# A change to a kernel

A Trainium2 kernel in raw Bass. Each change is traced through the code before it is run; then its result is given, and at the end why.

## The inputs

From the reference program:

~~~python
D_MODEL = 2048
BATCH = 1
SEQ = 256
DEPTH = 1
CHUNK = 64
EPS = 1e-6
NEG_INF = -1e30
D_MIX = D_MODEL
DIFF_WIDTH = D_MIX // 2
GMLP_WIDTH = D_MIX - DIFF_WIDTH
DIFF_HEADS = 8
DIFF_QK_DIM = DIFF_WIDTH // DIFF_HEADS // 2
DIFF_V_DIM = 2 * DIFF_QK_DIM
ROPE_DIMS = DIFF_QK_DIM // 4
ROPE_THETA = 500000.0
Q_BLOCK = 128
GMLP_GROUPS = 8
GMLP_GROUP_CH = GMLP_WIDTH // GMLP_GROUPS
GMLP_LEN = 128
Q_COLS = DIFF_HEADS * 2 * DIFF_QK_DIM
K_COLS = DIFF_HEADS * 2 * DIFF_QK_DIM
V_COLS = DIFF_HEADS * DIFF_V_DIM
U_COLS = GMLP_WIDTH
Z_COLS = GMLP_WIDTH
IN_COLS = Q_COLS + K_COLS + V_COLS + U_COLS + Z_COLS
PEER_HEADS = 8
PEER_N_KEYS = 128
PEER_N_EXPERTS = PEER_N_KEYS * PEER_N_KEYS
PEER_QUERY_DIM = 256
PEER_HALF = PEER_QUERY_DIM // 2
PEER_TOPK = 16
PEER_TOKEN_BLOCK = 128
kernel_name = "hymba_diffattn_gmlp_peer_block"
_drawn_inputs = setup_inputs
def setup_inputs(seed: int = 0) -> dict:
    key = jax.random.key(seed)
    ks = jax.random.split(key, 20)
    f32 = jnp.float32
    nrm = lambda k, shape, s: jax.random.normal(k, shape, f32) * s
    gain = lambda k, shape: 1.0 + 0.02 * jax.random.normal(k, shape, f32)
    return {
        "x": jax.random.normal(ks[0], (BATCH, SEQ, D_MODEL), f32),
        "mix_norm_g": gain(ks[1], (DEPTH, D_MODEL)),
        "w_in": nrm(ks[2], (DEPTH, D_MODEL, IN_COLS), D_MODEL ** -0.5),
        "lambda_q1": nrm(ks[3], (DEPTH, DIFF_QK_DIM), 0.1),
        "lambda_k1": nrm(ks[4], (DEPTH, DIFF_QK_DIM), 0.1),
        "lambda_q2": nrm(ks[5], (DEPTH, DIFF_QK_DIM), 0.1),
        "lambda_k2": nrm(ks[6], (DEPTH, DIFF_QK_DIM), 0.1),
        "subln_g": gain(ks[7], (DEPTH, DIFF_V_DIM)),
        "gmlp_z_norm_g": gain(ks[8], (DEPTH, GMLP_WIDTH)),
        "gmlp_w_s": nrm(ks[9], (DEPTH, GMLP_GROUPS, GMLP_LEN, GMLP_LEN), GMLP_LEN ** -0.5),
        "gmlp_b_s": gain(ks[10], (DEPTH, GMLP_GROUPS, GMLP_LEN)),
        "gmlp_out_g": gain(ks[11], (DEPTH, GMLP_WIDTH)),
        "w_out": nrm(ks[12], (DEPTH, D_MIX, D_MODEL), D_MIX ** -0.5),
        "ffn_norm_g": gain(ks[13], (DEPTH, D_MODEL)),
        "peer_w_q": nrm(ks[14], (DEPTH, D_MODEL, PEER_HEADS * PEER_QUERY_DIM), D_MODEL ** -0.5),
        "peer_sub_keys": nrm(ks[15], (DEPTH, PEER_HEADS, 2, PEER_N_KEYS, PEER_HALF), PEER_HALF ** -0.5),
        "peer_u": nrm(ks[16], (DEPTH, PEER_N_EXPERTS, D_MODEL), D_MODEL ** -0.5),
        "peer_v": nrm(ks[17], (DEPTH, PEER_N_EXPERTS, D_MODEL), 0.3),
        "final_norm_g": gain(ks[18], (D_MODEL,)),
    }
def setup_inputs(seed=0):
    import zlib
    import numpy as np
    out = dict(_drawn_inputs(seed))
    spreads = {}
    factors = {'lambda_q1': 3.294,
     'lambda_q2': 64.0,
     'subln_g': 12.623,
     'gmlp_z_norm_g': 21.557,
     'gmlp_b_s': 18.962,
     'gmlp_out_g': 10.647,
     'ffn_norm_g': 11.407,
     'final_norm_g': 8.046}
    for name, (base, spread) in spreads.items():
        noise = np.random.default_rng([zlib.crc32(name.encode()), seed]).standard_normal(out[name].shape)
        drawn = base * np.exp(spread * noise) if base else spread * noise
        out[name] = __import__('jax').numpy.asarray(drawn.astype(out[name].dtype))
    for name, factor in factors.items():
        out[name] = (out[name] * factor).astype(out[name].dtype)
    return out
~~~

## The kernel

This version passes the check below. Parts that the changes do not touch are left out, as marked.

~~~python
import math
import numpy as np
import concourse.bass as bass
from concourse import mybir
from contextlib import ExitStack
FP32 = mybir.dt.float32
FP32R = mybir.dt.float32r
U32 = mybir.dt.uint32
ALU = mybir.AluOpType
ACT = mybir.ActivationFunctionType
AX = mybir.AxisListType
P = 128
T, D = 256, 2048
TT = T // P
KT = D // P
HALF = D // 2
BANK = 512
HEADS, QK, VD = 8, 64, 128
# ... lines 19 to 27 left out
UNIT = 1024
N_PROJ, N_OUT, N_WQ = 5 * KT, 2 * KT, 2 * HC
OUT0 = N_PROJ
WQ0 = OUT0 + N_OUT
WQ_END = WQ0 + N_WQ
RAW_SLOTS, HI_SLOTS, LO_SLOTS = 4, 4, 2
# ... lines 34 to 39 left out
NS = 64
ND = T - NS
PICKS = PH * TOPK
COPIES = P // NS
NG = PICKS // COPIES
ROW_SLOTS, MORE_SLOTS = 4, 6
TMP_ROWS = 4
S0 = ND - P
# ... lines 48 to 65 left out
QUERY_BESIDE = range(WQ0 + 11, WQ_END, 2)
# ... lines 67 to 123 left out
SHIFT_AT = (246, 248)
# ... lines 125 to 137 left out
def hybrid_peer_block(nc, x, w_in, w_out, wq_t, keys_t, u_t, peer_u, peer_v, ws_t, bs_t, gain_t, ffn_gain, z_gain,
                      final_gain, lambdas, rope, out):
    ctx = ExitStack()
    with ctx:
        base = (nc.sbuf_base + 63) // 64 * 64
        def at(name, off, shape, dt=FP32):
            return nc.alloc_sbuf_tensor_at(name, shape, dt, offset=base + off)
        def sem(name):
            return ctx.enter_context(nc.semaphore(name))
        KB = 1024
# ... lines 148 to 156 left out
        XS = at("XS", 72 * KB, [P, TT, D])
# ... lines 158 to 190 left out
        RAW = at("RAW", 144 * KB, [P, RAW_SLOTS, UNIT])
        LO = at("LO", 160 * KB, [P, LO_SLOTS, UNIT], FP32R)
# ... lines 193 to 196 left out
        HI = at("HI", 168 * KB, [P, HI_SLOTS, UNIT], FP32R)
        X4 = at("X4", 184 * KB, [P, D])
        ACC4 = at("ACC4", 184 * KB, [P, D])
        FGAIN = at("FGAIN", 192 * KB, [P, D])
        PICKED = [at("PICKED0", 192 * KB, [P, HALF]), at("PICKED1", 196 * KB, [P, HALF]), at("PICKED2", 96 * KB, [P, HALF]),
                  at("PICKED3", 100 * KB, [P, HALF]), at("PICKED4", 104 * KB, [P, HALF]), at("PICKED5", 108 * KB, [P, HALF])]
        ONE = at("ONE", 104 * KB, [P, 2, 2, TOKB, NKEYS])
        off = [200 * KB]
        def small(name, shape, dt=FP32):
            n = 4 * int(np.prod(shape[1:]))
            t = at(name, off[0], shape, dt)
            off[0] += (n + 31) // 32 * 32
            return t
        W0 = at("W0", off[0], [P, 2, 2 * ND], FP32R)
        EG = small("EG", [P, 3, ND])
        off[0] = 200 * KB + 16 * ND
        PK4 = small("PK4", [P, 3, NG], U32)
        W1 = at("W1", XT0, [P, 2, 2 * ND], FP32R)
        W2 = at("W2", XT0 + 16 * ND, [P, 2, 2 * ND], FP32R)
        WHL = [W0, W1, W2]
        IDENT = small("IDENT", [P, P])
        IOTA = small("IOTA", [P, NKEYS])
        GT = small("GT", [P, 3, KT])
        BS = small("BS", [P, GROUPS])
        SS = small("SS", [P, 12])
        GS = small("GS", [P, 2, 3, TT, GROUPS])
        LAM = small("LAM", [P, 8])
        NB = small("NB", [P, 2, 2])
        LS = small("LS", [P, 2, 2])
        RL = small("RL", [P, 2, 2])
        GM = small("GM", [P, 3, PH])
        TMP = small("TMP", [P, ND])
# ... lines 229 to 235 stand in the diff
        hi_ready, used = sem("hi_ready"), sem("used")
        lo_ready = [sem(f"lo_ready{i}") for i in range(LO_SLOTS)]
        x_ready, small_ready = [sem(f"x_ready{i}") for i in range(2)], sem("small_ready")
        late_ready, sq_ready, inv_ready, xs_last = sem("late_ready"), sem("sq_ready"), sem("inv_ready"), sem("xs_last")
        gain_ready, row_scales = sem("gain_ready"), sem("row_scales")
        consts = sem("consts")
        dve_chain = sem("dve_chain")
        sums0 = sem("sums0")
        warm = sem("warm")
        bank_done = sem("bank_done")
        sums = sem("sums")
        means = sem("means")
        roots = sem("roots")
        rows_ready = sem("rows_ready")
        tr_done, tr_hi, tr_lo = sem("tr_done"), sem("tr_hi"), sem("tr_lo")
        evac = sem("evac")
        z_ready, sz_done, sz_read = sem("z_ready"), sem("sz_done"), sem("sz_read")
        z_gelu = sem("z_gelu")
        roped, qk_tr, qk_out = sem("roped"), sem("qk_tr"), sem("qk_out")
        scored, maxed, exped = sem("scored"), sem("maxed"), sem("exped")
        lam_sums, lam_exp, mixed_probs = sem("lam_sums"), sem("lam_exp"), sem("mixed_probs")
        first_heads, heads_ready, z_squares, junk_free = sem("first_heads"), sem("heads_ready"), sem("z_squares"), sem("junk_free")
        at_done, at_out, pv_done, pv_out = sem("at_done"), sem("at_out"), sem("pv_done"), sem("pv_out")
        x1_ready, x1_saved, x1_back = sem("x1_ready"), sem("x1_saved"), sem("x1_back")
        tile_out = sem("tile_out")
        keys_ready = [sem(f"keys_ready{i}") for i in range(4)]
        cleared = sem("cleared")
        sc_done, sc_out = sem("sc_done"), sem("sc_out")
        best_ready, gexp = sem("best_ready"), sem("gexp")
        picks, picks_tr, picks_out = sem("picks"), sem("picks_tr"), sem("picks_out")
        ring_ready = [sem(f"ring_ready{i}") for i in range(RING)]
        v_ready = [sem(f"v_ready{i}") for i in range(V_RING)]
        top_ready, low_dve, low_pool = sem("top_ready"), sem("low_dve"), sem("low_pool")
        top_used, low_used = sem("top_used"), sem("low_used")
# ... lines 270 to 276 stand in the diff
        halves, dots, dots_gelu = sem("halves"), sem("dots"), sem("dots_gelu")
        w_hi, w_lo, a_done, b_done = sem("w_hi"), sem("w_lo"), sem("a_done"), sem("b_done")
        shifted, rows_in = sem("shifted"), sem("rows_in")
        b_added, out_added = sem("b_added"), sem("out_added")
        scaled, act_scaled, gained = sem("scaled"), sem("act_scaled"), sem("gained")
        fg_ready, fin, stored = sem("fg_ready"), sem("fin"), sem("stored")
        v_view = peer_v.rearrange("(e j) d -> e j d", j=NKEYS)
        def raw_of(n):
            return RING_RAW[:, U_PLACE[n % RING], :] if n < N_U else V_RAW[:, V_PLACE[(n - N_U) % V_RING], :]
        def low_of(n):
            return RING_LO[:, U_PLACE[n % RING], :] if n < N_U else V_LO[:, V_PLACE[(n - N_U) % V_RING], :]
        def pair_of(ring, v):
            return ring[:, V_PLACE[v % V_RING]:V_PLACE[v % V_RING] + 2, :]
        def weights_of(v):
            j = unit_of(v)[0]
            return WHL[j // 2 % W_PAIRS][:, j % 2]
        def landing(n):
            return ring_ready[n % RING] if n < N_U else v_ready[(n - N_U) % V_RING]
        def landings(n):
            return n // RING + 1 if n < N_U else (n - N_U) // V_RING + 1
        block = ctx.enter_context(nc.Block())
        @block.sync
        def _(sp):
            def former(slot, count):
                sp.wait_ge(lo_ready[slot % 2], count)
            def load(slot, src):
                sp.dma_start(RAW[:, slot, :], src).then_inc(raw_ready[slot], 16)
            sp.dma_start(X[:, 1, 0:HALF], x[P:T, 0:HALF]).then_inc(x_ready[0], 16)
# ... lines 305 to 318 left out
            for g in range(2):
                load_rows(w_out, OUT0 + g * KT, g * UNIT)
            with sp.Fori(0, N_WQ // 4) as i:
                for r in range(4):
                    former(r, i * 2 + ((WQ0 + r) // 2 - 1))
                    load(r, wq_t[bass.ds(i * 2 + r // 2, 1), :, (r % 2) * UNIT:(r % 2 + 1) * UNIT]
                         .rearrange("a p n -> p (a n)"))
            for n in range(N_U + N_V):
                v = n - N_U
                if n < RAW_SLOTS:
                    m = WQ_END - RAW_SLOTS + n
                    sp.wait_ge(lo_ready[m % 2], m // 2 + 1)
                elif n < SHARED:
                    sp.wait_ge(used, WQ_END - SHARED + n + 1)
# ... lines 333 to 340 left out
                if n < N_U:
                    j, half = divmod(n, 2)
                    src = u_t[j, :, half * UNIT:(half + 1) * UNIT]
                else:
                    j, half = unit_of(v)
                    src = v_view[:, j, half * UNIT:(half + 1) * UNIT]
                sp.dma_start(raw_of(n), src).then_inc(landing(n), 16)
            stores = [(0, slice(HALF, HALF + BANK), fin, 1), (0, slice(HALF + BANK, D), fin, 2), (0, slice(0, HALF), act_scaled, 1),
                      (1, slice(HALF, D), fin, 4)]
            for tt, cols, done, count in stores:
                sp.wait_ge(done, count)
                sp.dma_start(out[tt * P:(tt + 1) * P, cols], X1R[:, tt, cols]).then_inc(stored, 16)
            sp.wait_ge(stored, 16 * (len(stores) + 1))
        @block.gpsimd
        def _(pool):
            nc.gpsimd.memset(IDENT[:], 0.0).then_inc(consts, 1)
            nc.gpsimd.iota(IOTA[:], [[1, NKEYS]], base=0, channel_multiplier=0,
                           allow_small_or_imprecise_dtypes=True).then_inc(consts, 1)
            pool.wait_ge(consts, 2)
            nc.gpsimd.affine_select(out=IDENT[:], in_=IDENT[:], compare_op=ALU.not_equal, fill=1.0, base=0,
                                    pattern=[[-1, P]], channel_multiplier=1).then_inc(consts, 1)
            pool.wait_ge(used, 4)
            pool.dma_start(ROPE[:], rope).then_inc(small_ready, 16)
            pool.dma_start(LAMV[:].rearrange("p a b -> p (a b)"), lambdas.broadcast_to([P, 4 * QK])).then_inc(small_ready, 16)
            pool.wait_ge(used, 10)
            pool.dma_start(WST[:], ws_t).then_inc(late_ready, 16)
            pool.dma_start(BS[:], bs_t).then_inc(late_ready, 16)
            pool.wait_ge(used, 16)
            pool.dma_start(ZG[:], z_gain.broadcast_to([P, HALF])).then_inc(late_ready, 16)
            pool.wait_ge(late_ready, 16 * 3)
            pool.wait_ge(consts, 3)
            nc.gpsimd.memset(WST[CHUNK:P, :, 0:CHUNK], 0.0).then_inc(consts, 1)
            pool.wait_ge(consts, 4)
            for n in range(BESIDE0 + 1, BESIDE1, 2):
                pool.wait_ge(hi_ready, n + 1)
# ... lines 376 to 408 stand in the diff
                nc.gpsimd.tensor_tensor(LO[:, n % 2, :], RAW[:, n % 4, :], HI[:, n % 4, :].bitcast(FP32),
                                        ALU.subtract).then_inc(lo_ready[n % 2], 1)
                if n == WQ0 + 11:
                    keys(2)
                if n == WQ0 + 17:
# ... lines 414 to 420 stand in the diff
                nc.gpsimd.tensor_tensor(low_of(n), raw_of(n), HI[:, n % HI_SLOTS, :].bitcast(FP32), ALU.subtract)\
                    .then_inc(low_pool, 1)
            def gather(k):
                dot, g, half = half_of(k)
                table = peer_u if dot else peer_v
                slot = row_slot(k)
                if ROW_SLOTS <= k < MORE_FROM:
                    pool.wait_ge(halves, k - ROW_SLOTS + 1)
                elif k >= MORE_FROM + MORE_SLOTS - ROW_SLOTS:
                    pool.wait_ge(halves, k - MORE_SLOTS + 1)
                elif k >= ROW_SLOTS:
                    pool.wait_ge(g_done, N_BATCH)
                pool.indirect_dma_start(PICKED[slot][:], None,
                                        table.rearrange("e (a c) -> (e a) c", a=2),
                                        bass.IndirectOffsetOnAxis(PK4[:, half, g:g + 1], 0))\
                    .then_inc(row_ready[slot], 16)
            for j in range(NKEYS):
                if by_pool(2 * j + 5):
                    pool.wait_ge(low_dve, LOW_COUNT[2 * j + 4])
                    low(2 * j + 5)
                if j == ROWS_SAVED_AT:
                    pool.wait_ge(spk, 1)
                    pool.dma_start(spk_dram, SPK[S0:P, :, :]).then_inc(spk_saved, 16)
                if j == ROWS_BACK_AT:
                    pool.wait_ge(spk_saved, 16)
                    for r in range(COPIES):
                        pool.dma_start(PK4[r * NS:(r + 1) * NS, :, :], spk_dram[:, :, r * NG:(r + 1) * NG]).then_inc(spk_back, 16)
                    pool.wait_ge(spk_back, 16 * COPIES)
# ... lines 449 to 456 left out
            late += [(FG[:, c * BANK:(c + 1) * BANK], final_gain[:, c * BANK:(c + 1) * BANK].broadcast_to([P, BANK]), fg_ready)
# ... lines 458 to 465 left out
            for half in range(2):
                cols = slice(half * HALF, (half + 1) * HALF)
                nc.gpsimd.tensor_tensor(X1R[NS:P, 1, cols], X1R[NS:P, 1, cols], ACC4[NS:P, cols], ALU.add).then_inc(rows_in, 1)
            for half in range(2):
                cols = slice(half * HALF, (half + 1) * HALF)
                pool.wait_ge(shifted, half + 1)
                pool.wait_ge(rows_in, half + 1)
                nc.gpsimd.tensor_tensor(X1R[NS:P, 1, cols], X1R[NS:P, 1, cols], OTHER[NS:P, cols], ALU.add).then_inc(rows_in, 1)
            pool.wait_ge(rows_in, 4)
            pool.wait_ge(fg_ready, 16 * D // BANK)
            for cols, count in ((slice(0, HALF), 3), (slice(HALF, HALF + BANK), 5)):
                for tt in (1, 0):
                    pool.wait_ge(out_added, count + 1 - tt)
                    nc.gpsimd.tensor_tensor(XG[:, tt, cols], X1R[:, tt, cols], FG[:, cols], ALU.mult).then_inc(gained, 1)
        @block.scalar
        def _(act):
            def hi_part(slot):
                nc.scalar.activation(HI[:, slot, :], RAW[:, slot, :], ACT.Copy).then_inc(hi_ready, 1)
            def hi(n):
                act.wait_ge(raw_ready[n % 4], 16 * (n // RAW_SLOTS + 1))
                if n >= HI_SLOTS:
                    act.wait_ge(used, n - (HI_SLOTS - 1))
# ... lines 488 to 515 left out
            def copy_out(g):
                act.wait_ge(row_scales, 1)
                for tt in range(TT):
                    for c in range(2):
                        act.wait_ge(used, KT * (g + 1))
# ... lines 521 to 596 left out
            for n in range(OUT0 + 4, OUT0 + 7):
# ... lines 598 to 602 left out
            for n in range(OUT0 + 7, OUT0 + 10):
# ... lines 604 to 606 left out
            for n in range(OUT0 + 10, WQ0 + 2):
                hi(n)
                if n in (OUT0 + KT + 8, OUT0 + KT + 10):
                    tt = (n - OUT0 - KT - 8) // 2
# ... lines 611 to 621 left out
            nc.scalar.activation(XS[:, 1, HALF:D], X[:, 1, HALF:D], ACT.Copy, scale=SS[:, 9:10]).then_inc(xs_last, 1)
            for kp in range(KT // 2):
                transposed_hi(kp, kp, 16 + kp + 1, 1)
            hi(WQ0 + 2)
            hi(WQ0 + 3)
# ... lines 627 to 631 left out
            for m in range(4, N_WQ):
                hi(WQ0 + m)
                if m >= 9 and m % 4 == 1:
                    pair_scores_out((m - 9) // 4)
            def top(n):
                act.wait_ge(landing(n), 16 * landings(n))
                if n < HI_SLOTS:
                    act.wait_ge(used, WQ_END - HI_SLOTS + n + 1)
# ... lines 640 to 642 left out
                nc.scalar.activation(HI[:, n % HI_SLOTS, :], raw_of(n), ACT.Copy).then_inc(top_ready, 1)
# ... lines 644 to 652 left out
            def picks_to_rows(o):
                tt = TILE_ORDER[o]
                act.wait_ge(picks_tr, o + 1)
                rows = S0 if tt else P
# ... lines 657 to 716 left out
            for v in range(N_V):
# ... lines 718 to 724 left out
                if v in SHIFT_AT:
                    half = SHIFT_AT.index(v)
                    cols = slice(half * HALF, (half + 1) * HALF)
                    act.wait_ge(w_lo, 40)
                    act.wait_ge(halves, HALVES)
                    nc.scalar.activation(OTHER[NS:P, cols], ACC4[0:NS, cols], ACT.Copy).then_inc(shifted, 1)
# ... lines 731 to 740 left out
            final_squares(1, slice(0, HALF), 3, 1)
            final_squares(0, slice(0, HALF), 4, 0)
            final_squares(1, slice(HALF, HALF + BANK), 5, 3)
            final_squares(0, slice(HALF, HALF + BANK), 6, 2)
            final_squares(1, slice(HALF + BANK, D), 7, 11)
            final_squares(0, slice(HALF + BANK, D), 8, 10)
# ... lines 747 to 752 left out
        def _(dve):
# ... lines 754 to 759 left out
            def split(u):
                v.tensor_tensor(LO[:, u % 2, :], RAW[:, u % 4, :], HI[:, u % 4, :].bitcast(FP32),
                                ALU.subtract).then_inc(lo_ready[u % 2], 1)
            def lo(n):
                if BESIDE0 <= n < BESIDE1 and n % 2 or n in QUERY_BESIDE:
                    return
                dve.wait_ge(hi_ready, n + 1)
                if n >= LO_SLOTS:
                    dve.wait_ge(used, n - (LO_SLOTS - 1))
                split(n)
            def mean(dst, src, n):
                v.tensor_scalar(dst, src, 1.0 / n, EPS, ALU.mult, ALU.add).then_inc(means, 1)
            def transposed_lo(kp, bank, count, gain):
                dve.wait_ge(tr_hi, count)
                for k in (2 * kp, 2 * kp + 1):
                    src = PS[:, bank, (k % 2) * T:(k % 2 + 1) * T]
                    hi_part = xT[:, k, 0, :].bitcast(FP32)
                    ins = v.scalar_tensor_tensor(xT[:, k, 1, :], src, GT[:, gain, k:k + 1], hi_part,
                                                 ALU.mult, ALU.subtract)
                ins.then_inc(tr_lo, 1)
            lo(0)
            transposed_lo(0, 4, 1, 0)
            lo(1)
            for kp in range(1, 4):
                transposed_lo(kp, 4 + kp, kp + 1, 0)
            lo(2)
            for kp in range(4, 8):
                transposed_lo(kp, kp, kp + 1, 0)
                lo(kp - 1)
            dve.wait_ge(small_ready, 16 * 2)
            def group_sums(rows, which, tt):
                link(v.tensor_tensor(SQ[:], rows, rows, ALU.mult))
                link(v.tensor_reduce(GS[:, which, 0, tt, :], SQ[:].rearrange("p (a b) -> p a b", b=P), AX.X, ALU.add))
            def group_scale(rows, which, tt):
                link(v.reciprocal(GS[:, which, 2, tt, :], GS[:, which, 1, tt, :]))
                by = rows.rearrange("p (a b) -> p a b", b=P)
                return v.tensor_tensor(by, by, GS[:, which, 2, tt, :].unsqueeze(2).broadcast_to([P, 8, P]), ALU.mult)
            def z_scale(tt):
                link(group_scale(z_of[tt], 0, tt))
                by = z_of[tt].rearrange("p (a b) -> p a b", b=P)
                v.tensor_tensor(by, by, z_gain3, ALU.mult).then_inc(z_ready, 1)
            def rotate(g, tt):
                rows = GRP[:, g, tt, :].rearrange("p (b d) -> p b d", d=QK)
                first, second = rows[:, :, 0:ROT], rows[:, :, ROT:2 * ROT]
                cos, sin = (ROPE[:, i, tt, :].unsqueeze(1).broadcast_to([P, 2 * HEADS, ROT]) for i in range(2))
                v.tensor_tensor(RT[:, 0], first, cos, ALU.mult)
                v.tensor_tensor(RT[:, 1], second, sin, ALU.mult)
                v.tensor_tensor(RT[:, 2], second, cos, ALU.mult)
                link(v.tensor_tensor(RT[:, 3], first, sin, ALU.mult))
                v.tensor_tensor(first, RT[:, 0], RT[:, 1], ALU.subtract)
                v.tensor_tensor(second, RT[:, 2], RT[:, 3], ALU.add).then_inc(roped, 1)
                dve.wait_ge(roped, 2 * g + tt + 1)
            def minus_lambda():
                maps = SQ[:, 0:2 * QK].rearrange("p (a b) -> p a b", a=2)
                link(v.tensor_tensor(maps, LAMV[:, 0:4:2, :], LAMV[:, 1:4:2, :], ALU.mult))
                v.tensor_reduce(LAM[:, 0:2], maps, AX.X, ALU.add).then_inc(lam_sums, 1)
            for n in range(7, ATT0 + 2):
                lo(n)
# ... lines 818 to 830 left out
            link(v.tensor_tensor(LAM[:, 4:5], LAM[:, 3:4], LAM[:, 2:3], ALU.subtract))
            link(v.tensor_scalar(LAM[:, 5:6], LAM[:, 4:5], -LAMBDA_INIT, None, ALU.add))
            def masked_max(c):
# ... lines 834 to 838 left out
                v.tensor_scalar(NB[:, c % 2, :], RL[:, c % 2, :], -(QK ** -0.5), None, ALU.mult).then_inc(maxed, 1)
            def subtract_maps(c):
# ... lines 841 to 845 left out
                link(v.tensor_tensor(RL[:, c % 2, 1:2], RL[:, c % 2, 1:2], LAM[:, 5:6], ALU.mult))
                link(v.tensor_scalar(PR[:, c % 2, 1, 0:keys], PR[:, c % 2, 1, 0:keys], RL[:, c % 2, 1:2], None, ALU.mult))
                v.scalar_tensor_tensor(AM[:, c % 2, 0:keys], PR[:, c % 2, 0, 0:keys], RL[:, c % 2, 0:1],
                                       PR[:, c % 2, 1, 0:keys], ALU.mult, ALU.add).then_inc(mixed_probs, 1)
# ... lines 850 to 853 left out
            link(v.tensor_scalar(GT[:, 2, 0:HEADS], GT[:, 2, 0:HEADS], 1.0 - LAMBDA_INIT, None, ALU.mult))
# ... lines 855 to 877 left out
            for m in range(2 * KT - 1):
                lo(ATT0 + m + 2)
# ... lines 880 to 890 left out
            lo(OUT0 + 1)
            lo(OUT0 + 2)
            z_scale(1)
            lo(OUT0 + 3)
            for tt in range(TT):
                for g in range(GROUPS):
                    dve.wait_ge(sz_done, 2 * tt + g // 4 + 1)
                    v.scalar_tensor_tensor(MIX[:, tt, HALF + g * P:HALF + (g + 1) * P],
                                           PS[:, 4 + 2 * tt + g // 4, (g % 4) * P:(g % 4 + 1) * P],
                                           BS[:, g:g + 1], GRP[:, U_, tt, g * P:(g + 1) * P],
                                           ALU.add, ALU.mult).then_inc(sz_read, 1)
                lo(OUT0 + 4 + tt)
            dve.wait_ge(sums, 2)
            mean(SS[:, 6:8], SS[:, 0:2], HALF)
            lo(OUT0 + 6)
            dve.wait_ge(roots, 5)
            link(v.reciprocal(SS[:, 8:10], SS[:, 6:8]))
            for tt in range(TT):
                v.tensor_scalar(MIX[:, tt, HALF:D], MIX[:, tt, HALF:D], SS[:, 8 + tt:9 + tt], None, ALU.mult)\
                    .then_inc(rows_ready, 1)
            lo(OUT0 + 7)
            for kp in range(4, 8):
                transposed_lo(kp, kp, 8 + kp + 1, 2)
                if kp == 5:
                    lo(OUT0 + 8)
            def residual(g, b):
                tt, c = divmod(b, 2)
                cols = slice(g * UNIT + c * BANK, g * UNIT + (c + 1) * BANK)
                if g == 1:
                    dve.wait_ge(*((bank_done, b + 1) if b < 3 else (used, WQ0)))
                v.tensor_tensor(X[:, tt, cols], PS[:, 4 * g + b, :], X[:, tt, cols], ALU.add).then_inc(x1_ready, 1)
            for n in range(OUT0 + 9, WQ0):
                lo(n)
                if OUT0 + KT + 2 <= n < OUT0 + KT + 6:
                    residual(0, n - OUT0 - KT - 2)
            def row_mean(tt):
                dve.wait_ge(sums, 4 + tt + 1)
                link(v.tensor_tensor(SS[:, 4 + tt:5 + tt], SS[:, tt:tt + 1], SS[:, 2 + tt:3 + tt], ALU.add))
                mean(SS[:, 6 + tt:7 + tt], SS[:, 4 + tt:5 + tt], D)
            def row_scale(tt, halves):
                dve.wait_ge(roots, 6 + tt)
                v.reciprocal(SS[:, 8 + tt:9 + tt], SS[:, 6 + tt:7 + tt]).then_inc(inv_ready, 1)
                dve.wait_ge(inv_ready, tt + 1)
                for half in range(halves):
                    cols = slice(half * HALF, (half + 1) * HALF)
                    v.tensor_scalar(XS[:, tt, cols], X[:, tt, cols], SS[:, 8 + tt:9 + tt], None, ALU.mult)\
                        .then_inc(rows_ready, 1)
            residual(1, 0)
            residual(1, 1)
            row_mean(0)
            residual(1, 2)
            residual(1, 3)
            row_scale(0, 2)
            dve.wait_ge(sums, 6)
            link(v.tensor_tensor(SS[:, 5:6], SS[:, 1:2], SS[:, 3:4], ALU.add))
            link(v.tensor_scalar(SS[:, 5:6], SS[:, 5:6], 1.0 / D, EPS, ALU.mult, ALU.add))
            dve.wait_ge(sums, 7)
# ... lines 948 to 954 stand in the diff
                v.tensor_reduce(dst, PS[:, bank, :].rearrange("p (a t) -> p t a", a=2), AX.X, ALU.add).then_inc(tile_out, 1)
            grid = [P, PH // 2, TOPK, TOPK]
            def top16(row, values, places):
                link(v.max(values[:, 0:8], row))
                v.max_index(places[:, 0:8], values[:, 0:8], row)
                link(v.match_replace(row, values[:, 0:8], row, FLOOR))
                link(v.max(values[:, 8:16], row))
                link(v.max_index(places[:, 8:16], values[:, 8:16], row))
            def choice(o):
                tt = TILE_ORDER[o]
                for c in range(HC):
                    dve.wait_ge(sc_out, c // 2 + 1)
                    top16(SC[:, tt, c, :], S16[:, tt, c, :], I16[:, tt, c, :])
                    yield
                dve.wait_ge(sc_out, HC // 2)
                link(v.tensor_copy(I16F[:, tt], I16[:, tt]))
                s1, s2 = S16[:, tt, 0:HC:2, :], S16[:, tt, 1:HC:2, :]
                lists = I16F[:, tt, 0:HC:2, :], I16F[:, tt, 1:HC:2, :]
                heads = [slice(0, PH // 2), slice(PH // 2, PH)]
                for rows, cols, at0 in ((slice(0, WIDE), TOPK, 0), (slice(WIDE, TOPK), NARROW, WIDE * TOPK)):
                    shape = [P, PH, rows.stop - rows.start, cols]
                    link(v.tensor_tensor(CAND[:, :, at0:at0 + shape[2] * cols].rearrange("p h (a b) -> p h a b", b=cols),
                                         s1[:, :, rows].unsqueeze(3).broadcast_to(shape),
                                         s2[:, :, 0:cols].unsqueeze(2).broadcast_to(shape), ALU.add))
                    yield
                for h in range(PH):
                    top16(CAND[:, h, :], BEST[:, h], CI[:, h])
                    yield
# ... lines 983 to 986 left out
                v.tensor_tensor(gates, BEST[:], BEST[:, :, 0:1].broadcast_to([P, PH, TOPK]), ALU.subtract)\
                    .then_inc(best_ready, 1)
                for half in range(2):
                    if half == 0:
# ... lines 991 to 995 left out
                    else:
                        link(v.tensor_copy(PLACE[:], CI[:]))
                        link(v.tensor_scalar(START[:], CF[:], float(NARROW), float(WIDE * (TOPK - NARROW)), ALU.mult, ALU.add))
                        link(v.scalar_tensor_tensor(START[:], CF[:], float(TOPK), START[:], ALU.mult, ALU.min))
                        link(v.tensor_tensor(CF[:], PLACE[:], START[:], ALU.subtract))
                    yield
                    for hs in heads:
                        link(v.tensor_tensor(EQ[:, hs], CF[:, hs].unsqueeze(3).broadcast_to(grid),
                                             IOTA[:, 0:TOPK].unsqueeze(1).unsqueeze(1).broadcast_to(grid), ALU.is_equal))
                        yield
                        link(v.tensor_tensor(EQ[:, hs], EQ[:, hs], lists[half][:, hs].unsqueeze(2).broadcast_to(grid), ALU.mult))
                        yield
                        link(v.tensor_reduce(ROWS[:, half].rearrange("p (h k) -> p h k", h=PH)[:, hs], EQ[:, hs], AX.X, ALU.add))
                        yield
                dve.wait_ge(gexp, o + 1)
                link(v.tensor_reduce(GM[:, 0, :], gates, AX.X, ALU.add))
                link(v.reciprocal(GM[:, 1, :], GM[:, 0, :]))
                v.tensor_tensor(gates, gates, GM[:, 1, :].unsqueeze(2).broadcast_to([P, PH, TOPK]), ALU.mult).then_inc(picks, 1)
                if not o:
                    dve.wait_ge(picks, 1)
                    link(v.scalar_tensor_tensor(SPK[:, 0, :], ROWS[:, 0], float(NKEYS), ROWS[:, 1], ALU.mult, ALU.add))
                    link(v.tensor_scalar(SPK[:, 0, :], SPK[:, 0, :], 1, None, ALU.logical_shift_left))
                    v.tensor_scalar(SPK[:, 1, :], SPK[:, 0, :], 1, None, ALU.bitwise_or)
                    v.tensor_copy(SPK[:, 2, :].bitcast(FP32), ROWS[:, 2]).then_inc(spk, 1)
                yield
            pieces = choice(0), choice(1)
            done = [0, 0]
            def piece():
                o = 0 if done[0] < PIECES else 1
# ... lines 1025 to 1031 stand in the diff
                c = (m - 3) // 2
# ... lines 1033 to 1038 stand in the diff
                        done[o] += 1
            def low_pair(v):
                if v >= N_V:
                    return
                n = N_U + v
                dve.wait_ge(top_ready, n + 2)
                slot = n % HI_SLOTS
                nc.vector.tensor_tensor(pair_of(V_LO, v), pair_of(V_RAW, v), HI[:, slot:slot + 2, :].bitcast(FP32), ALU.subtract)\
                    .then_inc(low_dve, 1)
            def low(n):
                if by_pool(n):
                    return
                dve.wait_ge(top_ready, n + 1)
                v.tensor_tensor(low_of(n), raw_of(n), HI[:, n % HI_SLOTS, :].bitcast(FP32), ALU.subtract).then_inc(low_dve, 1)
            def sum_halves(j):
                dve.wait_ge(low_used, 2 * j + 2)
                dve.wait_ge(copied, j + 1)
                if j > SPREAD0:
                    dve.wait_ge(landed, j - SPREAD0)
                dst = store[:, j, :] if j < SPREAD0 else TMP[:]
                v.tensor_tensor(dst.rearrange("p (q c) -> p q c", q=TMP_ROWS),
                                PS[:, j % S_BANKS, 0:ND].rearrange("p (q c) -> p q c", q=TMP_ROWS), TMPL, ALU.add).then_inc(summed, 1)
            def one_hots(b):
                if b == 0:
                    dve.wait_ge(picks_out, TT)
                if b > 1:
                    dve.wait_ge(g_done, b - 1)
                t0 = b * TOKB
                v.tensor_tensor(ONE[:, b % 2], IOTA[:].unsqueeze(1).unsqueeze(1).broadcast_to([P, 2, TOKB, NKEYS]),
                                EG[:, 0:2, t0:t0 + TOKB].unsqueeze(3).broadcast_to([P, 2, TOKB, NKEYS]), ALU.is_equal)\
                    .then_inc(compared, 1)
            def apply_gates(b):
# ... lines 1071 to 1074 left out
                v.tensor_tensor(part, part, PS[:, G_BANK + b % 2, 0:TOKB * NKEYS]
                                .rearrange("p (t j) -> p j t", t=TOKB)[:, 0:j0, :], ALU.mult).then_inc(g_mul, 1)
            def land(j):
# ... lines 1078 to 1080 left out
                v.tensor_tensor(store[:, j, 0:t], store[:, j, 0:t], TMP[:, 0:t], ALU.mult).then_inc(landed, 1)
            def half_rows(k):
                dot, g, half = half_of(k)
                cols = slice(half * HALF, (half + 1) * HALF)
                rows = PICKED[row_slot(k)][:]
                dve.wait_ge(row_ready[row_slot(k)], 16 * slot_count(k))
                if k == N_DOTS:
                    dve.wait_ge(dots_gelu, 1)
                    link(v.tensor_tensor(DOTS[:, 0, :], DOTS[:, 0, :], PK4[:, 2, :].bitcast(FP32), ALU.mult))
                if dot:
                    if k == 0:
                        dve.wait_ge(cleared, 1)
                        dve.wait_ge(x4_ready, 16 * (COPIES - 1))
                    ins = v.tensor_tensor_reduce(rows, rows, X4[:, cols], 1.0, 0.0, ALU.mult, ALU.add, DOTS[:, half, g:g + 1])
                elif g == 0:
                    ins = v.tensor_scalar(ACC4[:, cols], rows, DOTS[:, 0, g:g + 1], None, ALU.mult)
                else:
                    dve.wait_ge(halves, k - 1)
                    ins = v.scalar_tensor_tensor(ACC4[:, cols], rows, DOTS[:, 0, g:g + 1], ACC4[:, cols], ALU.mult, ALU.add)
# ... lines 1100 to 1103 left out
            def weights_lo(q):
                dve.wait_ge(w_hi, q + 1)
                j, pair = 2 * q, WHL[q % W_PAIRS]
                for dst, first, end in ((ND, P, ND), (2 * ND - P, 0, P)):
                    ins = v.tensor_tensor(pair[:, :, dst:dst + end - first], store[:, j:j + 2, first:end],
                                          pair[:, :, first:end].bitcast(FP32), ALU.subtract)
# ... lines 1110 to 1148 left out
            def add_out(c):
                cols = slice(c * BANK, (c + 1) * BANK)
                dve.wait_ge(b_done, c + 1)
                v.tensor_tensor(X1R[0:NS, 1, cols], PS[0:NS, BANK_B[c], :], X1R[0:NS, 1, cols], ALU.add).then_inc(b_added, 1)
                dve.wait_ge(b_added, c + 1)
                v.tensor_tensor(X1R[0:NS, 1, cols], PS[NS:P, BANK_B[c], :], X1R[0:NS, 1, cols], ALU.add).then_inc(out_added, 1)
# ... lines 1155 to 1159 left out
            link(v.tensor_scalar(SS[:, 4:6], SS[:, 0:2], 1.0 / D, EPS, ALU.mult, ALU.add))
            link(v.scalar_tensor_tensor(SS[:, 4:6], SS[:, 2:4], 1.0 / D, SS[:, 4:6], ALU.mult, ALU.add))
            dve.wait_ge(sums, 7 + 6)
            v.scalar_tensor_tensor(SS[:, 6:8], SS[:, 10:12], 1.0 / D, SS[:, 4:6], ALU.mult, ALU.add).then_inc(means, 1)
# ... lines 1164 to 1168 left out
            for tt in range(TT):
                cols = slice(HALF, HALF + BANK)
                dve.wait_ge(gained, 4 - tt)
                v.tensor_scalar(X1R[:, tt, cols], XG[:, tt, cols], SS[:, 8 + tt:9 + tt], None, ALU.mult).then_inc(fin, 1)
                cols = slice(HALF + BANK, D)
                v.scalar_tensor_tensor(X1R[:, tt, cols], X1R[:, tt, cols], SS[:, 8 + tt:9 + tt], FG[:, cols],
                                       ALU.mult, ALU.mult).then_inc(fin, 1)
        @block.tensor
        def _(pe):
# ... lines 1178 to 1185 left out
            def row_unit(u, bank, high, low, first, last, low_ready, free=None, between=None, x_low_ready=None):
                h, l = HI[:, u % 4, :], LO[:, u % 2, :]
                halves = [slice(c * BANK, (c + 1) * BANK) for c in range(2)]
# ... lines 1189 to 1207 left out
                ins.then_inc(used, 1)
            def column_unit(u, bank, low_ready, ready=None):
                def tile(kk):
                    return (KT // 2) * (u % 2) + kk, slice(kk * P, (kk + 1) * P)
                def high_part(kk):
# ... lines 1213 to 1215 left out
                    return mm(PS[:, bank, :], HI[:, u % 4, cols], xT[:, k].rearrange("p a t -> p (a t)"),
# ... lines 1217 to 1220 left out
                for kk in range(8):
# ... lines 1222 to 1224 left out
                    mm(PS[:, bank, 0:T], LO[:, u % 2, cols], xT[:, k, 0, :], start=False, stop=False)
                high_part(7).then_inc(used, 1)
            def x_part(k, part):
                return lambda tt: xT[:, k, part, tt * P:(tt + 1) * P]
            def high_ready(n):
                pe.wait_ge(hi_ready, n + 1)
            def low_ready(n):
                return lambda: pe.wait_ge(lo_ready[n % 2], n // 2 + 1)
# ... lines 1233 to 1247 left out
            def scores(c):
# ... lines 1249 to 1252 left out
                for m in range(2):
                    half = slice(QK * m, QK * (m + 1))
                    last = mm(PS[:, m, 0:keys], QT[half, h, tt * P:(tt + 1) * P], KTr[half, h, 0:keys],
# ... lines 1256 to 1273 left out
            for g in range(5):
                for k in range(KT):
# ... lines 1276 to 1278 left out
                    if g == 0:
                        pe.wait_ge(tr_hi, k // 2 + 1)
                        def x_low_ready():
                            pe.wait_ge(tr_lo, k // 2 + 1)
                    if g == 1 and k == 0:
                        pe.wait_ge(tr_lo, 8)
# ... lines 1285 to 1300 left out
                    if g == Q_ and k == 1:
                        pe.wait_ge(tr_lo, 4)
# ... lines 1303 to 1333 left out
            for g in range(2):
                for k in range(KT):
                    n = OUT0 + g * KT + k
                    if g == 0:
                        pe.wait_ge(tr_lo, 8 + max(4, k // 2 + 1))
# ... lines 1339 to 1345 left out
                    elif k == 0:
                        pe.wait_ge(tr_lo, 16)
                    if n >= WQ0 - 2:
# ... lines 1349 to 1351 left out
            high_ready(WQ0 - 1)
            last_two = ((KT - 2, WQ0 - 2), (KT - 1, WQ0 - 1))
            def tail_product(tt, c, k, n, part, low):
                cols = slice(c * BANK, (c + 1) * BANK)
                table = LO[:, n % 2, cols] if low else HI[:, n % 4, cols]
# ... lines 1357 to 1361 left out
            low_ready(WQ0 - 2)()
            low_ready(WQ0 - 1)()
# ... lines 1364 to 1367 left out
            for c in range(2):
                for k, n in last_two:
                    tail_product(1, c, k, n, 0, False)
                    tail_product(1, c, k, n, 1, False)
                    ins = tail_product(1, c, k, n, 0, True)
                    if c:
                        ins.then_inc(used, 1)
                if c == 0:
                    ins.then_inc(bank_done, 1)
            pe.wait_ge(x1_ready, 8)
            for tt, half in ((0, 0), (0, 1), (1, 0), (1, 1)):
                if tt and half:
                    pe.wait_ge(xs_last, 1)
                else:
                    pe.wait_ge(rows_ready, 2 + 2 * tt + half + 1)
                transpose_tiles(XS, range(8 * half, 8 * half + 8), 4 * half, tt)
            def pair_scores(q):
                pe.wait_ge(tile_out, 2 * q + 2)
                pe.wait_ge(keys_ready[q // 2], 16)
                if q >= 4:
                    pe.wait_ge(sc_out, q - 3)
                for tt in range(TT):
                    for c in (2 * q, 2 * q + 1):
                        at0 = (2 * tt + c % 2) * NKEYS
                        last = mm(PS[:, 4 + q % 4, at0:at0 + NKEYS], QTQ[:, c, tt * P:(tt + 1) * P], KEYS[:, c, :],
                                  start=True, stop=True)
                last.then_inc(sc_done, 1)
            for m in range(N_WQ):
                n = WQ0 + m
                high_ready(n)
# ... lines 1398 to 1404 stand in the diff
                pe.wait_ge(ones, b + 1)
                if b > 1:
                    pe.wait_ge(g_put, b - 1)
                for t in range(TOKB):
                    last = mm(PS[:, G_BANK + b % 2, t * NKEYS:(t + 1) * NKEYS], ONE[:, b % 2, 0, t, :], ONE[:, b % 2, 1, t, :],
                              start=True, stop=True)
                last.then_inc(g_done, 1)
            def picks_transposed(o):
                pe.wait_ge(picks, o + 1)
                for r in range(3):
                    last = nc.tensor.transpose(PS[:, 7 - o, r * P:(r + 1) * P], ROWS[:, r, :], IDENT[:])
                last.then_inc(picks_tr, 1)
            def low_wait(n):
                pe.wait_ge(low_pool if by_pool(n) else low_dve, LOW_COUNT[n])
            def score_high(n, kk):
                j, half = divmod(n, 2)
                k = DT * half + kk
                return mm(PS[:, j % S_BANKS, 0:2 * ND].rearrange("p (a t) -> p a t", a=2),
                          HI[:, n % HI_SLOTS, kk * P:(kk + 1) * P], xT[:, k, :, 0:ND], start=k == 0, stop=False)
            def score_low(n, kk):
                j, half = divmod(n, 2)
                k = DT * half + kk
                return mm(PS[:, j % S_BANKS, 0:ND], low_of(n)[:, kk * P:(kk + 1) * P], xT[:, k, 0, 0:ND],
                          start=False, stop=k == KT - 1)
            for n in range(N_U):
                j = n // 2
                pe.wait_ge(top_ready, n + 1)
                if n % 2 == 0:
# ... lines 1433 to 1455 left out
            def value_high(v, c):
                cols, w, b = HI[:, v % HI_SLOTS, c * BANK:(c + 1) * BANK], weights_of(v), 2 * unit_of(v)[1] + c
# ... lines 1458 to 1500 left out
def kernel(**inputs):
# ... lines 1502 to 1507 left out
    arrays = {
# ... lines 1509 to 1521 left out
        "ffn_gain": a["ffn_norm_g"].reshape(1, D),
# ... lines 1523 to 1529 left out
    args = [nc.dram_tensor(k, w.shape, mybir.dt.from_np(w.dtype), kind="ExternalInput").ap() for k, w in arrays.items()]
    out = nc.dram_tensor("out", [T, D], FP32, kind="ExternalOutput").ap()
# ... lines 1532 to 1534 left out
~~~

## The check

Each version is built for the chip and then run in the instruction-level simulator with its race detector on. The run must end, and the outputs must be finite and agree with the reference within bounds. A version can fail by a data race, a semaphore race, a deadlock, NaN or inf, wrong values, a read of memory that it has not written, or a refusal by the build. The simulator fills memory that was never written with NaN and refuses most reads of bytes that still belong to an earlier tile.

## Change 1, to the kernel above

~~~diff
--- before.py
+++ after.py
@@ -229,7 +229,6 @@
         DOTS = small("DOTS", [P, 2, NG])
         PS = ctx.enter_context(nc.psum_tensor("PS", [P, 8, BANK], FP32))
         x1_dram = nc.dram_tensor("x1_spill", [T, D], FP32).ap()
-        xs_dram = nc.dram_tensor("xs_spill", [NS, D], FP32).ap()
         xg_dram = nc.dram_tensor("xg_spill", [NS, D], FP32).ap()
         spk_dram = nc.dram_tensor("spk_spill", [NS, 3, PICKS], U32).ap()
         raw_ready = [sem(f"raw_ready{i}") for i in range(RAW_SLOTS)]
@@ -270,7 +269,7 @@
         summed, gelus, landed = sem("summed"), sem("gelus"), sem("landed")
         copied = sem("copied")
         compared, ones, g_done, g_mul, g_put = sem("compared"), sem("ones"), sem("g_done"), sem("g_mul"), sem("g_put")
-        xs_saved, fgain_ready, xs_back = sem("xs_saved"), sem("fgain_ready"), sem("xs_back")
+        fgain_ready = sem("fgain_ready")
         x4_scaled, xg_saved, x4_ready = sem("x4_scaled"), sem("xg_saved"), sem("x4_ready")
         spk, spk_saved, spk_back = sem("spk"), sem("spk_saved"), sem("spk_back")
         row_ready = [sem(f"row_ready{i}") for i in range(MORE_SLOTS)]
@@ -376,33 +375,34 @@
                 pool.wait_ge(used, n - (LO_SLOTS - 1))
                 nc.gpsimd.tensor_tensor(LO[:, n % 2, :], RAW[:, n % 4, :], HI[:, n % 4, :].bitcast(FP32),
                                         ALU.subtract).then_inc(lo_ready[n % 2], 1)
+            pool.wait_ge(used, OUT0 + KT)
+            for half in range(2):
+                cols = slice(half * HALF, (half + 1) * HALF)
+                pool.dma_start(FGAIN[:, cols], ffn_gain[:, cols].broadcast_to([P, HALF])).then_inc(fgain_ready, 16)
             pool.wait_ge(x1_ready, 8)
             for tt in range(TT):
                 pool.dma_start(x1_dram[tt * P:(tt + 1) * P, :], X[:, tt, :]).then_inc(x1_saved, 16)
             pool.wait_ge(rows_ready, 5)
-            pool.wait_ge(xs_last, 1)
-            pool.dma_start(xs_dram, XS[S0:P, TT - 1, :]).then_inc(xs_saved, 16)
+            pool.wait_ge(hi_ready, WQ0 + 2)
+            pool.wait_ge(used, WQ0)
+            nc.gpsimd.tensor_tensor(LO[:, 1, :], RAW[:, (WQ0 + 1) % 4, :], HI[:, (WQ0 + 1) % 4, :].bitcast(FP32), ALU.subtract)\
+                .then_inc(lo_ready[1], 1)
             nc.gpsimd.memset(DOTS[:], 0.0).then_inc(cleared, 1)
             def keys(q):
                 pool.dma_start(KEYS[:, 4 * q:4 * q + 4, :], keys_t[:, 4 * q:4 * q + 4, :]).then_inc(keys_ready[q], 16)
             pool.wait_ge(used, WQ0 + 1)
             keys(0)
-            pool.wait_ge(used, WQ0 + 2)
+            pool.wait_ge(lo_ready[1], (WQ0 + 1) // 2 + 1)
+            pool.wait_ge(cleared, 1)
+            pool.wait_ge(xs_last, 1)
+            pool.wait_ge(fgain_ready, 16 * 2)
             for half in range(2):
                 cols = slice(half * HALF, (half + 1) * HALF)
-                pool.dma_start(FGAIN[:, cols], ffn_gain[:, cols].broadcast_to([P, HALF])).then_inc(fgain_ready, 16)
+                nc.gpsimd.tensor_tensor(X4[S0:P, cols], XS[S0:P, TT - 1, cols], FGAIN[S0:P, cols], ALU.mult).then_inc(x4_scaled, 1)
+            pool.wait_ge(x4_scaled, 2)
+            pool.dma_start(xg_dram, X4[S0:P, :]).then_inc(xg_saved, 16)
             pool.wait_ge(used, WQ0 + 5)
             keys(1)
-            pool.wait_ge(xs_saved, 16)
-            pool.wait_ge(used, WQ0 + 6)
-            pool.dma_start(X4[0:NS, :], xs_dram).then_inc(xs_back, 16)
-            pool.wait_ge(fgain_ready, 16 * 2)
-            pool.wait_ge(xs_back, 16)
-            for half in range(2):
-                cols = slice(half * HALF, (half + 1) * HALF)
-                nc.gpsimd.tensor_tensor(X4[0:NS, cols], X4[0:NS, cols], FGAIN[0:NS, cols], ALU.mult).then_inc(x4_scaled, 1)
-            pool.wait_ge(x4_scaled, 2)
-            pool.dma_start(xg_dram, X4[0:NS, :]).then_inc(xg_saved, 16)
             for n in QUERY_BESIDE:
                 pool.wait_ge(hi_ready, n + 1)
                 pool.wait_ge(used, n - (LO_SLOTS - 1))
@@ -414,7 +414,7 @@
                     keys(3)
                 if n == WQ0 + 21:
                     pool.wait_ge(xg_saved, 16)
-                    for r in range(1, COPIES):
+                    for r in range(COPIES - 1):
                         pool.dma_start(X4[r * NS:(r + 1) * NS, :], xg_dram).then_inc(x4_ready, 16)
             def low(n):
                 pool.wait_ge(top_ready, n + 1)
@@ -948,7 +948,6 @@
             v.scalar_tensor_tensor(SS[:, 7:8], SS[:, 10:11], 1.0 / D, SS[:, 5:6], ALU.mult, ALU.add).then_inc(means, 1)
             row_scale(1, 1)
             lo(WQ0)
-            lo(WQ0 + 1)
             for kp in range(KT // 2):
                 transposed_lo(kp, kp, 16 + kp + 1, 1)
             def add_halves(dst, bank):
@@ -1025,7 +1024,6 @@
                 if done[o] < PIECES:
                     next(pieces[o])
                     done[o] += 1
-            dve.wait_ge(xs_saved, 16)
             for m in range(2, N_WQ + 2):
                 if m < N_WQ:
                     lo(WQ0 + m)
@@ -1033,6 +1031,8 @@
                 if m % 2 and c >= 0:
                     dve.wait_ge(used, WQ0 + 2 * c + 2)
                     add_halves(QTQ[:, c, :], c % 2)
+                if m == 8:
+                    dve.wait_ge(x4_scaled, 2)
                 if m % 2 == 0 and 0 <= (m - 8) // 2 < EARLY:
                     for o in range(TT):
                         next(pieces[o])
@@ -1398,7 +1398,7 @@
                 if m >= 4 and m % 2 == 0:
                     pe.wait_ge(tile_out, m // 2 - 1)
                 column_unit(n, m // 2 % 2, low_ready(n),
-                            (lambda k: pe.wait_ge(tr_lo, 16 + max(2, k // 2 + 1))) if m < 2 else None)
+                            (lambda k: pe.wait_ge(tr_lo, 16 + k // 2 + 1)) if m < 2 else None)
                 if m >= 5 and m % 4 == 1:
                     pair_scores((m - 5) // 4)
             def spread(b):
~~~

### Trace

1. Hunks in order.
- `xs_dram` removed.
- Semaphores `xs_saved`, `xs_back` removed; `fgain_ready` kept.
- Pool: the `FGAIN` load moves up behind `used >= OUT0 + KT`; the `XS` spill goes; Pool takes the low part of unit `WQ0 + 1` (`LO[:, 1]`, `RAW`, `HI`, `lo_ready[1]`); `X4[S0:P]` is computed from `XS` and `FGAIN` behind waits on `lo_ready[1]`, `cleared`, `xs_last`, `fgain_ready`; `xg_dram` is saved from `X4[S0:P]`.
- Pool: the copy back runs `range(COPIES - 1)`.
- DVE: `lo(WQ0 + 1)` removed.
- DVE: `wait_ge(xs_saved, 16)` removed; `wait_ge(x4_scaled, 2)` added at `m == 8`.
- PE: the `tr_lo` wait becomes `16 + k // 2 + 1`.

2. Numbers. KT = 16, `OUT0` = 80, `WQ0` = 112, `OUT0 + KT` = 96. NS = 64, ND = 192, S0 = 64, COPIES = 2. Unit 113 uses RAW slot 1, HI slot 1, LO slot 1. Unit n of PE brings `used` to n + 1. Byte ranges: LO 160 to 168 KiB, HI 168 to 184, X4 184 to 192, FGAIN 192 to 200, XS 72 to 88.

3. Pool's new low part. It waits `hi_ready >= 114`, which ACT's `hi(113)` gives; that call ends the loop `range(OUT0 + 10, WQ0 + 2)` and needs `used >= 110`. It also waits `used >= 112`, the same bound as `lo(113)` (`n - (LO_SLOTS - 1)`), so PE's reads of `LO[:, 1]` for unit 111 are complete: both `used` increments of the tail sit on matmuls, and the Trainium skill (TensorE: Matmul & The Clock Gate) states that matmuls complete in program order. DVE's write of `LO[:, 1]` for 111 precedes PE's `low_ready(WQ0 - 1)()`. All operands are SBUF, the form equals the passing Pool loop with an FP32R destination, and GpSimd may write SBUF.

4. Count on `lo_ready[1]`. Odd unit n brings it to n // 2 + 1: 111 gives 56, 113 gives 57. PE's `low_ready(113)` waits 57, and Pool's own wait is `113 // 2 + 1` = 57. Can another increment supply 57? The next is DVE's `lo(115)`, behind `used >= 114`, which needs unit 113, which needs 57. SP's `former` for i = 1, r = 1 waits 2 + 55 = 57 on `lo_ready[1]` before it overwrites RAW slot 1 with unit 117; Pool's read is then complete. `hi(117)` waits `used >= 114`, which follows the increment through PE. The increments stay in one chain.

5. Can Pool block before that point? It waits `x1_ready >= 8` and `rows_ready >= 5`. `rows_ready` is 2 after the MIX scaling, 4 after `row_scale(0, 2)`, 5 after `row_scale(1, 1)`. All of these come before `lo(WQ0)` on DVE and need nothing from unit 113's low part. The later Pool waits: `used >= 113` needs unit 112 (DVE `lo(112)` and `tr_lo` 17 to 20), `cleared >= 1` is Pool's own memset, `xs_last` comes from ACT before `transposed_hi`. DVE's wait at `m == 8` for `x4_scaled >= 2` depends on none of DVE's later work. No cycle appears.

6. PE's `tr_lo` wait. For m = 0, k runs 0 to 7 and waits 17 to 20; for m = 1, k runs 8 to 15 and waits 21 to 24. Each `transposed_lo(kp)` covers k = 2kp and 2kp + 1, so the `xT` reads are covered. But why was there `max(2, ...)`? The second purpose is the output bank: `m // 2 % 2` = 0 for m = 0, and the matmul writes `PS[:, bank, :]`, bank 0 only. DVE reads bank kp in `transposed_lo(kp, kp, ...)`; bank 0 is finished at `tr_lo` = 17, and it waited `tr_hi >= 17`, so ACT's read of bank 0 is finished too. k = 0 waits 17. Bank 1 is first written at m = 2, after unit 113 has waited up to 24. Where `ready` is called inside `column_unit` is left out; the old wait depended on the same call. With bank 0 alone written, 17 suffices, and DVE on bank 1 is in a different bank, which the Trainium skill (PSUM — Partial Sum Buffer) allows.

7. The earlier `FGAIN` load. It writes 192 to 200 KiB once `used >= 96`, instead of `used >= 114`. Printed sharers of those bytes are `PICKED0` and `PICKED1`, written by the gathers much later in Pool's order. Lines 193 to 196, between LO and HI, are left out and may place earlier tensors there. `used >= 96` means the first `w_out` group's matmuls are complete, so any tensor read only by the projection or attention matmuls is free. The later gathers into `PICKED0` follow `x4_scaled >= 2`, which Pool waits for, so the `FGAIN` reads are done.

8. The `X4` write. It now happens after `used >= 113`, where before it followed `used >= 118` and covered partitions 0 to 63; now partitions 64 to 127. Printed sharer: `ACC4`, written by DVE after the dot reads. Other tenants of 184 to 192 KiB would be in the lines left out. The three operands all start at partition 64, so each Q7 core reads its own partitions.

9. Is `XS[64:128, 1]` written before Pool reads it? Columns 0 to 1023 come from `row_scale(1, 1)`, covered by `rows_ready >= 5`; columns 1024 to 2047 from ACT, covered by `xs_last >= 1`. `FGAIN` is broadcast to all 128 partitions by two DMAs, and the wait is the full 32.

10. Who overwrites `XS` afterwards? The removed `xs_saved` wait stood before the m loop; its replacement stands at `m == 8`, just before `next(pieces[o])`, since `(m - 8) // 2` = 0 first holds at m = 8. So the `choice` buffers are guarded. Unguarded now are `add_halves` at m = 3, 5, 7 (c = 0, 1, 2) into `QTQ`, whose offset is left out, and ACT's `pair_scores_out`, first at m = 9 behind `hi(121)`, `used >= 118`. `keys(0)` issues before the `XS` read; in the passing code it also issued after the spill with no wait on `xs_saved`, which would have raced had `KEYS[:, 0:4]` shared `XS`. `keys(1)` follows `x4_scaled >= 2`. ACT's score copies follow PE's `keys_ready` wait; for q = 0 that is only `keys(0)`, and in the old code the link was DVE's `tile_out`. Whether `SC` shares `XS` is not printed.

11. Copy back. r = 0 writes `X4[0:64]` from `xg_dram` after `xg_saved >= 16`; one DMA gives `x4_ready` = 16, and DVE waits `16 * (COPIES - 1)` = 16. Partitions 64 to 127 were written by Pool before the save, which precedes that DMA through `xg_saved`. Both halves hold XS rows times gain, as before. The removed DVE wait and `xs_back` have no other printed users.

12. Weighing. No printed line gives a fault: counts agree, no cycle forms, values match. The riskiest new access is Pool's read of `XS`, closed against DVE's `choice` writes by `dve.wait_ge(x4_scaled, 2)`; the residual risk is an unprinted tenant of the `XS`, `X4` or `FGAIN` bytes, which would show as a data race. The forecast is a pass.

Verdict before the run: it passes the check (chance of passing: 66 in 100).

### Result

The version passed the check. It also gave the right result on a Trainium2 chip.

## Why change 1 passed

A near version failed with a data race:

~~~text
RaceCondition: Serialization hazard (Pool instruction with Q7 core 4 writing SBUF partitions 64-79 then Pool instruction with Q7 core 0 writing SBUF partitions 64-79): the earlier instruction is Pool instruction #32 and engine Pool is only synchronized with Pool instructions through #31 when the current instruction issues; two Q7 cores both reading, or both writing, the same 16 SBUF partitions at the same time can corrupt data and hang the Pool engine (seen on trn2 hardware). Make the Pool engine wait for the earlier instruction's completion before it issues the current one.
Earlier instruction:
[cut]
~~~

From that version to this one:

~~~diff
--- before.py
+++ after.py
@@ -394,4 +394,5 @@
             keys(0)
             pool.wait_ge(lo_ready[1], (WQ0 + 1) // 2 + 1)
+            pool.wait_ge(cleared, 1)
             pool.wait_ge(xs_last, 1)
             pool.wait_ge(fgain_ready, 16 * 2)
~~~

The weak place was the new Pool multiply `nc.gpsimd.tensor_tensor(X4[S0:P, cols], XS[S0:P, TT - 1, cols], FGAIN[S0:P, cols], ALU.mult)`. It starts at partition S0 = 64. In a Pool compute instruction the Q7 cores are counted from the operand's start partition, so core 0 writes partitions 64-79. The Pool compute instruction just before it is `memset(DOTS[:], 0.0)`, which starts at partition 0, so core 4 writes 64-79.

The rule comes from the message: two Q7 cores must not both read, or both write, the same 16 partitions at once. It is stated by partition, and `DOTS` and `X4` share no bytes. The Trainium skill (GPSIMD Engine Reference) states that consecutive Pool instructions are no barrier between cores.

The near version was synchronized only through #31, one short of #32. The message's listing of #32 is cut, but the code identifies it. The `lo_ready[1] >= 57` wait covers the low part into `LO[:, 1, :]`, and the memset is the only Pool compute instruction between that and the multiply. `pool.wait_ge(cleared, 1)` closes that gap. Before the change the multiply ran on `X4[0:NS]` from partition 0, so the core maps agreed. The message says the hazard can corrupt data and hang Pool on trn2; the near version on a chip is not run.

The trace in hindsight. The pass was reached without the risk that mattered. No step tested the start-64 multiply against the preceding start-0 Pool instructions. Step 5 treated `cleared >= 1` only as a possible deadlock. Step 8, "so each Q7 core reads its own partitions", dismissed the hazard: core 0 serves partitions 64-79 here, where core 4 wrote in the earlier instruction. Step 12 therefore named the wrong riskiest access. The counts in steps 3 to 6 (114, 112, 57, 17 to 24) hold. Steps 6, 7, 8 and 10 rested on left-out lines. The run with the race detector settles their doubts about unprinted tenants of `XS`, `X4` and `FGAIN`.

To carry over. When a change makes a Pool compute instruction start at a different partition than the Pool instructions before it, check that Pool is synchronized with the completion of each earlier one where the two both read, or both write, the same 16 partitions, even where the tensors share no bytes.
